# A change to a kernel

A Trainium2 kernel in raw Bass. Each change is traced through the code before it is run; then its result is given, and at the end why.

## The inputs

From the reference program:

~~~python
D_MODEL = 1024
BATCH = 1
SEQ = 2048
DEPTH = 2
DEC_BATCH = 8
DEC_SEQ = 1
PAST_LEN = 2048
PAGE_SIZE = 128
D_MIX = D_MODEL
A_HEADS = 8
A_KV_HEADS = 2
A_HEAD_DIM = 64
A_GROUP = A_HEADS // A_KV_HEADS
A_WIDTH = A_HEADS * A_HEAD_DIM
KV_WIDTH = A_KV_HEADS * A_HEAD_DIM
WINDOW = 128
BLOCK = 128
ROPE_THETA = 10000.0
B_WIDTH = D_MIX // 4
B_HEAD_DIM = 64
B_HEADS = B_WIDTH // B_HEAD_DIM
DECAY_LORA = 32
AAA_LORA = 32
B_SHIFT = 3 * B_WIDTH + DECAY_LORA + AAA_LORA
LNX_EPS = 1e-5 * 8 ** 2
C_WIDTH = D_MIX - A_WIDTH - B_WIDTH
C_BLOCKS = 4
C_BLOCK_DIM = C_WIDTH // C_BLOCKS
CONV_W = 4
LRU_C = 8.0
EPS = 1e-6
IN_SIZES = (A_WIDTH, KV_WIDTH, KV_WIDTH, A_WIDTH, B_SHIFT, B_WIDTH, C_WIDTH, C_WIDTH)
P_IN = sum(IN_SIZES)
IN_OFFSETS = tuple(int(o) for o in np.cumsum(IN_SIZES)[:-1])
B_OFFSETS = (B_WIDTH, 2 * B_WIDTH, 3 * B_WIDTH, 3 * B_WIDTH + DECAY_LORA)
kernel_name = "hymba_swa_rwkv7_rglru_step"
~~~

The reference program's inputs, by name, type and shape:

~~~text
x_prompt: float32 [1, 2048, 1024]
x_sample: float32 [8, 1, 1024]
c_prompt: float32 [1, 1024]
c_sample: float32 [8, 1024]
cache_swa_k: float32 [2, 8, 128, 2, 64]
cache_swa_v: float32 [2, 8, 128, 2, 64]
state_rwkv_shift: float32 [2, 8, 832]
state_rwkv_wkv: float32 [2, 8, 4, 64, 64]
state_lru_conv: float32 [2, 8, 3, 256]
state_lru_h: float32 [2, 8, 256]
norm_pre: float32 [2, 1024]
norm_post: float32 [2, 1024]
w_mod: float32 [2, 1024, 3072]
b_mod: float32 [2, 3072]
w_in: float32 [2, 1024, 2880]
w_out: float32 [2, 1024, 1024]
attn_sinks: float32 [2, 8]
rwkv_mu: float32 [2, 832]
rwkv_w0: float32 [2, 256]
rwkv_w_up: float32 [2, 32, 256]
rwkv_a0: float32 [2, 256]
rwkv_a_up: float32 [2, 32, 256]
rwkv_k_k: float32 [2, 256]
rwkv_k_a: float32 [2, 256]
rwkv_r_k: float32 [2, 4, 64]
rwkv_lnx_w: float32 [2, 256]
rwkv_lnx_b: float32 [2, 256]
lru_conv_w: float32 [2, 4, 256]
lru_conv_b: float32 [2, 256]
lru_gate_a_w: float32 [2, 4, 64, 64]
lru_gate_a_b: float32 [2, 256]
lru_gate_x_w: float32 [2, 4, 64, 64]
lru_gate_x_b: float32 [2, 256]
lru_lambda: float32 [2, 256]
~~~

## The kernel

This version passes the check below. Parts that the changes do not touch are left out, as marked.

~~~python
from contextlib import ExitStack
import numpy as np
import concourse.bass as bass
from concourse import mybir
ALU = mybir.AluOpType
ACT = mybir.ActivationFunctionType
F32 = mybir.dt.float32
BF16 = mybir.dt.bfloat16
AX_X = mybir.AxisListType.X
P = 128
D = 1024
KC = D // P
SEQ = 2048
NT = SEQ // P
DEPTH = 2
B = 8
HD = 64
HALF = HD // 2
HEADS = 8
KV = 2
CH = 64
NCH = P // CH
PAIRS = 2
U = PAIRS * NCH
# ... lines 25 to 44 left out
for _name, _n in (("ident", 128), ("ones", 128), ("mst", 128), ("ms", 128), ("mit", 128), ("reset", 256)):
# ... lines 46 to 51 left out
def DONE(n):
    return n + 2
def BEFORE(n):
    return n + 1
# ... lines 56 to 68 left out
def over(ap, axis, count):
    v = ap.unsqueeze(axis)
    shape = list(v.shape)
    shape[axis] = count
    return v.to_broadcast(shape)
TILE_SEMS = """x_squared x_root xn_ready xT_lo xT_hi hT_lo hT_hi
# ... lines 75 to 81 stand in the diff
 y_mm y_sums y_root yn_ready ynT_mm yB_ready ytm_ready
# ... lines 83 to 93 stand in the diff
ACT_STEPS = """root silu tw sig w kknorm gates lru_exps lru_root exp yroot oroot""".split()
DVE_STEPS = """sq ms h proj xs u kksq bonus_in skk vdiag bonus qrows s_new sr y neg ysq lru_t var pd h_new pt ys osq oms""".split()
SAMPLE_SEMS = ("pe", "act", "dve", "x_s", "in_small", "kv_in", "stored")
def AT(step, l):
# ... lines 98 to 101 left out
    [(C_GA + 128 * j, 128) for j in range(4)]
DGROUPS = ((C_R, 512, (0, 1, 2, 3)), (C_V, 448, (4, 5, 6, 7)), (C_Q, 512, (8, 9, 10, 11)), (C_XC, 384, (12, 13, 14)),
           (C_GB, 512, (15, 16, 17, 18)), (C_GA, 512, (19, 20, 21, 22)))
MODG = 3 * D // 512
# ... lines 106 to 114 stand in the diff
            return ctx.enter_context(nc.sbuf_tensor(name, shape, dt))
        def sem(name):
            return ctx.enter_context(nc.semaphore(name))
        Win = sb("w_in", [P, KC, PIN])
# ... lines 119 to 137 left out
        qk = sb("qk", [P, 640])
        rope = sb("rope", [P, 64])
# ... lines 140 to 144 left out
        RA = sb("RA", [P, 2048])
        RB = sb("RB", [P, 1024])
        small = sb("small", [P, 64])
        tw = sb("tw", [2 * LORA, P])
        W1 = sb("W1", [P, 4, 256])
        W2 = sb("W2", [P, 4, 256])
        Ep = sb("Ep", [P, 256])
# ... lines 152 to 157 stand in the diff
        RH = sb("RH", [P, PAIRS, HD])
        Ub = sb("Ub", [P, PAIRS, HD])
# ... lines 160 to 166 stand in the diff
        xsT = sb("xsT", [P, KC, B])
        sgw, cum, cx, Em = (W1[:, k, :] for k in range(4))
        Ex = cx
        NW = W1[:, 0:2, :].rearrange("p w (u c) -> p w u c", c=CH)
        kap, rti = KR[:, :, 0, :], KR[:, :, 1, :]
        bti, kti = BK[:, 0], BK[:, 1]
        half = [slice(0, HD), slice(HD, P)]
        av, kkv, kmod, tmp = (W2[:, k, :] for k in range(4))
# ... lines 175 to 177 left out
        G24 = G[:, 0, :].rearrange("p (u w c) -> p u w c", u=U, w=2)
        G3T = G[:, 1, 0:256].rearrange("p (u c) -> p u c", c=CH)
        xr = G[:, 0:2, :].rearrange("p a b -> p (a b)")
        ob = RA[:, 1024:2048]
        lu, lgr, lgi, lth, laa, la2 = (RA[:, 256 * k:256 * k + 256].rearrange("p (c t) -> p c t", c=2)
# ... lines 183 to 185 left out
        rot = RB[:, 0:640]
        s = {k: sem("s_" + k) for k in TILE_SEMS + list(TILE_STEPS)}
        smp = {k: sem("d_" + k) for k in SAMPLE_SEMS}
        L = {k: sem("l_" + k) for k in (
            "const", "prm", "win", "wout", "wmod0", "wmod1", "wmod2", "wmod3", "wmod4", "wmod5", "mod_mm", "modT_mm", "row_mm", "row_out", "silu_c", "mod_out", "gpc", "gp_mm",
            "gp_out", "sp1", "sp2", "sp3", "cleared", "settled", "padded", "cast", "state", "x_in", "rope_in", "xr_in", "y_out",
            "dve_t", "dve_x", "pool_t", "pool_x", "pool_w", "act_t", "dve_l", "act_l", "zeros", "layer_end", "dve_d")}
        at = [0]
# ... lines 194 to 216 left out
        dhp = Q[:, :, :].rearrange("p u c -> p (u c)").rearrange("p (k b) -> p k b", b=CG)
# ... lines 218 to 244 left out
        ident = con("ident")
        ones = con("ones")
        rowbuf = [hT[:, 0, 4 * b:4 * b + 4, :].rearrange("p k t -> p (k t)") for b in range(2)]
        PS = {k: ctx.enter_context(nc.psum_tensor(k, [P, 512], F32))
              for k in ("G0", "G1", "M0", "M1", "M2", "M3", "M4", "M5")}
        G0, G1, M0, M1, M2, M3, M4, M5 = PS["G0"], PS["G1"], PS["M0"], PS["M1"], PS["M2"], PS["M3"], PS["M4"], PS["M5"]
        HB = (M5, M2)
        block = ctx.enter_context(nc.Block())
        @block.sync
        def _(sp):
            sp.sem_inc(L["y_out"], 16)
            sp.sem_inc(L["state"], 16)
# ... lines 257 to 260 left out
            for l in range(DEPTH):
# ... lines 262 to 265 left out
                def load(i, n):
                    sp.dma_start(xa[:, :], rows(src, i)).then_inc(L["x_in"], 16)
                    sp.wait_ge(s["rope_ready"], BEFORE(n))
                    sp.dma_start(rope[:, :], d["rope"][i]).then_inc(L["rope_in"], 16)
# ... lines 270 to 276 left out
                if l == 0:
                    sp.wait_ge(L["mod_mm"], 24 - NWM + 1)
                    sp.dma_start(Win[:, :, :], d["w_in"][0]).then_inc(L["win"], 16)
                    sp.dma_start(Wout[:, :, :], d["w_out"][0]).then_inc(L["wout"], 16)
# ... lines 281 to 306 left out
                if l < DEPTH - 1:
# ... lines 308 to 310 left out
                    sp.dma_start(Wout[:, :, :], d["w_out"][l + 1]).then_inc(L["wout"], 16)
# ... lines 312 to 318 left out
        def _(pe):
            for name in PE_SEMS:
                pe.sem_inc(s[name], TILE_STEPS.get(name, 1))
# ... lines 322 to 337 left out
            with pe.Fori(0, DEPTH) as l:
# ... lines 339 to 369 left out
                def x_hi(m):
                    pe.wait_ge(s["hT_lo"], DONE(m))
# ... lines 372 to 374 left out
                def fill_rk(m, H):
                    pe.wait_ge(s["hT_hi"], DONE(m))
                    pe.wait_ge(s["gbc_out"], BEFORE(m))
# ... lines 378 to 380 left out
                def fill_vwk(m, H):
                    pe.wait_ge(s["yA_tm"], BEFORE(m))
# ... lines 383 to 386 left out
                def front(m):
                    pe.wait_ge(s["xs_ready"], DONE(m))
                    pe.wait_ge(s["pT1_dve"], BEFORE(m))
                    T(M1[:, 0:P], xs[:, 4, :])
                    T(M1[:, P:2 * P], xs[:, 5, :]).then_inc(s["vbT_mm"], 1)
                    pe.wait_ge(s["tw_ready"], DONE(m))
                    pe.wait_ge(s["pT1_act"], BEFORE(m))
                    for k in range(4):
                        last = mm(M0[:, P * k:P * k + P], lora[:, P * k:P * k + P], tw[:, :], start=True, stop=True)
                    last.then_inc(s["lora_mm"], 1)
                    pe.wait_ge(s["sq_ready"], DONE(m))
                    pe.wait_ge(s["ytm_ready"], BEFORE(m))
                    mm(M2[:, 0:256], ones, tmp, start=True, stop=True).then_inc(s["kksum_mm"], 1)
                def tile(n, b, ahead):
                    H, Hn = hT[:, b], hT[:, 1 - b]
                    pe.wait_ge(s["vwk_out"], DONE(n))
                    for j in range(2):
                        channels(G1[:, P * j:P * j + P], H, C_XC + P * j, P)
                    fill(G1[:, 2 * P:3 * P], H, C_VA, P, range(KC)).then_inc(s["xv_mm"], 1)
                    pe.wait_ge(s["rk_out"], DONE(n))
                    fill(G0, H, C_Q, 512, range(0, 6))
                    pe.wait_ge(s["conv_ready"], DONE(n))
                    for k in range(4):
                        last = mm(M3[:, P * k:P * k + P], gatew[:, k, :], lu[:, k % 2, :], start=True, stop=True)
                    last.then_inc(s["lru_mm"], 1)
                    fill(G0, H, C_Q, 512, range(6, KC)).then_inc(s["q_mm"], 1)
                    pe.wait_ge(s["bonus_in"], DONE(n))
                    pe.wait_ge(s["xv_out"], DONE(n))
                    mm(G1[:, 0:256], ones, bonv[:, :], start=True, stop=True).then_inc(s["bonus_mm"], 1)
                    pe.wait_ge(s["bd_ready"], DONE(n))
                    pe.wait_ge(s["a_ready"], DONE(n))
                    pe.wait_ge(s["vst_ready"], DONE(n))
                    pe.sem_inc(L["settled"], 1)
# ... lines 420 to 425 left out
                    pe.wait_ge(s["gates_ready"], DONE(n))
                    pe.wait_ge(s["o_ready"], BEFORE(n))
                    pe.sem_inc(L["settled"], 1)
# ... lines 429 to 436 left out
                    def squares(level):
                        pe.sem_inc(L["settled"], 1)
# ... lines 439 to 444 left out
                    def multiply(level):
# ... lines 446 to 449 left out
                        pe.sem_inc(L["settled"], 1)
# ... lines 451 to 456 left out
                    pe.wait_ge(s["ntn_ready"], DONE(n))
# ... lines 458 to 460 left out
                    pe.sem_inc(L["settled"], 1)
# ... lines 462 to 468 left out
                    pe.wait_ge(s["q_init"], DONE(n))
# ... lines 470 to 475 left out
                    pe.wait_ge(s["rope_ready"], DONE(n))
# ... lines 477 to 486 left out
                    def scores(j, ma, mb):
                        for m in (ma, mb):
                            mm(m[:, :].rearrange("p (c k) -> p c k", c=2), identb[:, :], over(mk[:, :], 1, 2),
# ... lines 490 to 499 left out
                    if ahead:
                        pe.wait_ge(s["q_out"], DONE(n))
# ... lines 502 to 514 left out
                    def right_side(m):
                        prev = S[:, m % 2]
                        pe.sem_inc(L["settled"], 1)
                        for p in range(PAIRS):
                            u = NCH * p + m
                            for r, o in zip(half, HB):
                                mm(o[r, HD * p:HD * p + HD], kap[r, u, :], prev[r, p, :], start=True, stop=False)
                            for r, o in zip(half, HB):
                                last = mm(o[r, HD * p:HD * p + HD], G24[r, u, 0, :], Vst[r, u, :], start=False, stop=True)
                        last.then_inc(s["rh_mm"], 1)
                    def solve(m):
                        pe.wait_ge(s["rh_ready"], STEP(n, m + 1, 2))
                        pe.sem_inc(L["settled"], 1)
                        for p in range(PAIRS):
                            u = NCH * p + m
                            for r, o in zip(half, HB):
                                last = mm(o[r, HD * p:HD * p + HD], Q[r, u, :], RH[r, p, :], start=True, stop=True)
                        last.then_inc(s["u_mm"], 1)
                    def next_state(m):
                        prev = S[:, m % 2]
                        pe.wait_ge(s["u_act"], STEP(n, m + 1, 2))
                        pe.sem_inc(L["settled"], 1)
                        for p in range(PAIRS):
                            u = NCH * p + m
                            c = slice(P + HD * p, P + HD * p + HD)
                            for r, o in zip(half, HB):
                                mm(o[r, c], ident[r, r], prev[r, p, :], start=True, stop=False)
                            for r, o in zip(half, HB):
                                mm(o[r, c], bkT[r, 0, u, :], Ub[r, p, :], start=False, stop=False)
                            for r, o in zip(half, HB):
                                mm(o[r, c], bkT[r, 1, u, :], Vst[r, u, :], start=False, stop=True)
                    def outputs(m):
                        prev = S[:, m % 2]
                        for p in range(PAIRS):
                            u = NCH * p + m
                            c = slice(256 + HD * u, 256 + HD * u + HD)
                            for r, o in zip(half, HB):
                                mm(o[r, c], rti[r, u, :], prev[r, p, :], start=True, stop=False)
                            for r, o in zip(half, HB):
                                mm(o[r, c], G3T[r, u, :], Ub[r, p, :], start=False, stop=False)
                            for r, o in zip(half, HB):
# ... lines 556 to 563 left out
                    if ahead:
# ... lines 565 to 567 left out
                    if ahead:
# ... lines 569 to 592 left out
                    if ahead:
# ... lines 594 to 599 left out
                    for u in range(U):
                        last = T(M3[0:HD, P * u:P * u + P], ytm[:, u, :])
                    last.then_inc(s["ynT_mm"], 1)
                    if ahead:
                        fill_vwk(n + 1, Hn)
                    pe.wait_ge(s["yC_ready"], DONE(n))
# ... lines 606 to 614 left out
                    if ahead:
                        front(n + 1)
                    project(1, M4).then_inc(s["o1_mm"], 1)
                x_lo(l * NT)
                x_hi(l * NT)
# ... lines 620 to 627 stand in the diff
                tile(l * NT + NT - 2, 0, True)
                tile(l * NT + NT - 1, 1, False)
                one = con("reset")[:, 1:2].to_broadcast([P, P])
                pe.wait_ge(s["o1_mm"], BEFORE((l + 1) * NT))
# ... lines 632 to 652 left out
                mm(M2[:, 0:16], ones, dq1[:, :], start=True, stop=True).then_inc(smp["pe"], 1)
# ... lines 654 to 661 left out
                pe.wait_ge(smp["act"], AT("kknorm", l))
                mm(M2[:, :], ones, dT1[:, 0:512], start=True, stop=True)
# ... lines 664 to 669 left out
                mm(M2[:, :], ones, dT1[:, 0:512], start=True, stop=True)
# ... lines 671 to 685 left out
                mm(M2[:, 0:64], Vnd[0:8, :], Pnd[0:8, :], start=True, stop=False, skip_group_check=True)
                for b in range(B):
                    last = mm(M2[:, 8 * b:8 * b + 8], Vc[:, b, :], PTd[:, 8 * b:8 * b + 8], start=False, stop=True,
# ... lines 689 to 702 left out
        def _(act):
            for name in ACT_SEMS:
                act.sem_inc(s[name], TILE_STEPS.get(name, 1))
            A = nc.scalar.activation
            link = Link(act, L["act_t"], 1)
            act.wait_ge(L["const"], 48)
            A(cT[:, :, :], cT[:, :, :], ACT.Silu).then_inc(L["silu_c"], 1)
            A(identb[:, :], ident, ACT.Copy).then_inc(L["cast"], 1)
            A(mkprev[:, :, :], RB[:, 0:256].rearrange("p (a b) -> p a b", a=2), ACT.Copy).then_inc(L["cast"], 1)
            A(mk[:, P:2 * P], RB[:, 256:384], ACT.Copy).then_inc(L["cast"], 1)
            with act.Fori(0, DEPTH) as l:
                act.wait_ge(s["o1_mm"], BEFORE(l * NT))
# ... lines 715 to 733 left out
                def x_square(m):
                    act.wait_ge(L["x_in"], (m + 1) * 16)
                    act.wait_ge(s["rope_ready"], BEFORE(m))
                    A(RB[:, :], xa[:, :], ACT.Square, accum_out=small[:, 0:1]).then_inc(s["x_squared"], 1)
                def h_lo(m, H):
# ... lines 739 to 742 left out
                    last.then_inc(s["hT_lo"], 1)
                def copy_rk(m):
                    act.wait_ge(s["rk_mm"], DONE(m))
                    act.wait_ge(s["carried"], BEFORE(m))
                    A(pB[:, 0:4, 1:P + 1], G0[:, :].rearrange("p (c t) -> p c t", c=4), ACT.Copy).then_inc(s["rk_out"], 1)
                def copy_vwk(m):
                    act.wait_ge(s["vwk_mm"], DONE(m))
                    A(pB[:, 4:6, 1:P + 1], G1[:, 0:256].rearrange("p (c t) -> p c t", c=2), ACT.Copy)
                    A(pB[0:64, 6, 1:P + 1], G1[0:64, 256:384], ACT.Copy).then_inc(s["pB_ready"], 1)
                    A(qk[:, 512:640], G1[:, 384:512], ACT.Copy).then_inc(s["vwk_out"], 1)
                def low_rank(m):
                    act.wait_ge(s["xs_ready"], DONE(m))
                    A(tw[0:32, :], xs[0:32, 6, :], ACT.Tanh)
                    A(tw[32:64, :], xs[32:64, 6, :], ACT.Copy).then_inc(s["tw_ready"], 1)
# ... lines 757 to 762 stand in the diff
                    for p in range(PAIRS):
# ... lines 764 to 769 stand in the diff
                    A(Ex, cx, ACT.Exp, scale=-DECAY).then_inc(s["exps_ready"], 1)
                def tile(n, b, ahead):
                    act.wait_ge(s["xv_mm"], DONE(n))
                    act.wait_ge(s["conv_ready"], BEFORE(n))
                    A(xcb[:, :, 3:P + 3], G1[:, 0:256].rearrange("p (c t) -> p c t", c=2), ACT.Copy)
                    act.wait_ge(s["window_moved"], BEFORE(n))
                    A(Vt[:, 1, :], G1[:, 256:384], ACT.Copy).then_inc(s["xv_out"], 1)
                    act.wait_ge(s["lru_mm"], DONE(n))
# ... lines 778 to 780 left out
                    last.then_inc(s["gates_ready"], 1)
                    act.wait_ge(s["gates_ready"], DONE(n))
                    act.wait_ge(s["q_mm"], DONE(n))
                    A(qk[:, 0:512], G0[:, :], ACT.Copy).then_inc(s["q_out"], 1)
                    def power(level):
                        act.wait_ge(s["inv_mm"], STEP(n, level, 5))
                        if level == 1:
                            act.wait_ge(s["q_init"], DONE(n))
# ... lines 789 to 791 left out
                        A(NW[half[0], w:], M0[half[0], 256 * w:512].rearrange("p (w u c) -> p w u c", u=U, c=CH),
# ... lines 793 to 795 left out
                    for r, m in zip(half, (M3, M4)):
# ... lines 797 to 800 left out
                    for c in range(2):
                        A(lth[:, c, :], lgr[:, c, :], ACT.Tanh, scale=spc[:, 11, c:c + 1])
                        last = A(laa[:, c, :], lgr[:, c, :], ACT.Exp, scale=spc[:, 9, c:c + 1])
                    link.start(n)
                    link(last)
                    link.end()
                    A(la2, laa, ACT.Square).then_inc(s["lru_exps"], 1)
                    power(3)
# ... lines 809 to 814 stand in the diff
                    act.wait_ge(s["ga_mm"], DONE(n))
                    A(stB[:, :], G1[:, :], ACT.Copy).then_inc(s["ga_copied"], 1)
                    power(5)
                    def exps(j, ma, mb, neg, es, done):
# ... lines 819 to 826 left out
                    def solved(m):
                        act.wait_ge(s["u_mm"], STEP(n, m + 1, 2))
                        for r, o in zip(half, HB):
# ... lines 830 to 832 left out
                    if ahead:
# ... lines 834 to 844 left out
                    act.wait_ge(s["o1_mm"], BEFORE(n))
                    A(yT[:, 4:8, :], G0[:, :].rearrange("p (c t) -> p c t", c=4), ACT.Silu).then_inc(s["gbc_out"], 1)
                    if ahead:
# ... lines 848 to 850 left out
                    if ahead:
# ... lines 852 to 855 left out
                    if ahead:
# ... lines 857 to 869 left out
                A(dr2[:, :], dr1[:, :], ACT.Sqrt).then_inc(smp["act"], 1)
# ... lines 871 to 883 left out
                A(dkk[:, :], M2[:, 0:16], ACT.Sqrt).then_inc(smp["act"], 1)
                act.wait_ge(smp["pe"], AT("lru_mm", l))
# ... lines 886 to 894 left out
                act.wait_ge(smp["dve"], AT("lru_t", l))
                A(dth[:, :, :], dth[:, :, :], ACT.Sqrt, scale=-1.0).then_inc(smp["act"], 1)
# ... lines 897 to 901 left out
                A(dq2[:, :], dq1[:, :], ACT.Sqrt).then_inc(smp["act"], 1)
                act.wait_ge(smp["dve"], AT("oms", l))
                A(dr2[:, :], dr1[:, :], ACT.Sqrt).then_inc(smp["act"], 1)
        @block.gpsimd
        def _(pool):
            for name in POOL_SEMS:
                pool.sem_inc(s[name], 1)
# ... lines 909 to 917 stand in the diff
                    xlink.start(m)
                    pool.wait_ge(s["x_squared"], DONE(m))
                    pool.sem_inc(L["pool_w"], 1)
# ... lines 921 to 948 stand in the diff
        @block.vector
        def _(dve):
            for name in DVE_SEMS:
                dve.sem_inc(s[name], TILE_STEPS.get(name, 1))
            tt, stt, ts = nc.vector.tensor_tensor, nc.vector.scalar_tensor_tensor, nc.vector.tensor_scalar
            cp, red, rcp, ms = nc.vector.tensor_copy, nc.vector.tensor_reduce, nc.vector.reciprocal, nc.vector.memset
# ... lines 955 to 960 stand in the diff
            ms(xs[:, :, :], 0.0).then_inc(L["cleared"], 1)
            dve.wait_ge(L["cleared"], 1)
            dve.wait_ge(L["cast"], 3)
            link = Link(dve, L["dve_t"], DVE_T)
            front = Link(dve, L["dve_x"], DVE_X)
            ll = Link(dve, L["dve_l"], DVE_L)
            dl = Link(dve, L["dve_d"], DVE_D)
            dve.sem_inc(L["layer_end"], 1)
            with dve.Fori(0, DEPTH) as l:
# ... lines 970 to 972 left out
                cp(cpad[:, :, 0:1 + B], cT[:, :, :]).then_inc(L["padded"], 1)
# ... lines 974 to 981 left out
                cp(mk[:, 0:P], mkprev[:, 0, :]).then_inc(L["zeros"], 1)
                dve.wait_ge(L["zeros"], l + 1)
                dve.wait_ge(L["prm"], (l + 1) * 48)
                for g in range(MODG):
                    dve.wait_ge(L["mod_mm"], l * 24 + 4 * (g + 1))
                    cp(rowbuf[g % 2], (G0, G1)[g % 2][:, :]).then_inc(L["row_out"], 1)
                dve.wait_ge(L["modT_mm"], l + 1)
                ll(tt(mod[:, :, :], M0[:, 0:216].rearrange("p (q b) -> p q b", q=24), over(par("bmod"), 2, 9), ALU.add))
                ll(ts(gs[:, :, :], mod[:, 8:16, :], 1.0, None, ALU.add))
                tt(gs[:, :, :], gs[:, :, :], over(par("npre"), 2, 9), ALU.mult).then_inc(L["mod_out"], 1)
                tt(gpc[:, :, :], mod[:, 16:24, :], over(par("npost"), 2, 9), ALU.mult).then_inc(L["gpc"], 1)
                dve.wait_ge(L["gp_mm"], l + 1)
                ts(gp[:, 0:512], M1[:, :], ROOT_D, None, ALU.mult)
                ts(gp[:, 512:1024], M2[:, :], ROOT_D, None, ALU.mult).then_inc(L["gp_out"], 1)
                lam = par("lam")
                ll(ts(spc[:, 10, :], lam, -1.0, None, ALU.mult))
                tt(spc[:, 0, :], lam, spc[:, 10, :], ALU.max).then_inc(L["sp1"], 1)
                dve.wait_ge(L["sp2"], 2 * l + 1)
                ll(ts(spc[:, 2, :], spc[:, 1, :], 1.0, None, ALU.add))
                ll(ts(spc[:, 3, :], spc[:, 2, :], -1.0, None, ALU.add))
                ts(spc[:, 4, :], spc[:, 3, :], 0.0, None, ALU.is_equal).then_inc(L["sp3"], 1)
                dve.wait_ge(L["sp3"], 2 * l + 1)
                ll(tt(spc[:, 3, :], spc[:, 3, :], spc[:, 4, :], ALU.add))
                ll(rcp(spc[:, 6, :], spc[:, 3, :]))
# ... lines 1006 to 1010 left out
                ll(ts(spc[:, 8, :], spc[:, 10, :], 0.0, None, ALU.max))
                ll(tt(spc[:, 8, :], spc[:, 8, :], spc[:, 6, :], ALU.add))
                ts(spc[:, 11, :], spc[:, 8, :], LRU_C, None, ALU.mult)
                ts(spc[:, 9, :], spc[:, 8, :], -LRU_C, None, ALU.mult).then_inc(L["sp3"], 1)
                dve.wait_ge(L["sp3"], 2 * l + 2)
                ll.end()
                def x_mean(m):
                    front.start(m)
                    dve.wait_ge(s["x_root"], DONE(m))
                    ts(xa[:, :], xa[:, :], small[:, 7:8], ROOT_D, ALU.mult, ALU.mult).then_inc(s["xn_ready"], 1)
                def h_hi(m, H):
                    dve.wait_ge(s["xT_hi"], DONE(m))
                    for k in range(4, 8):
                        last = ts(H[:, k, :], G0[:, P * (k - 4):P * (k - 4) + P], gs[:, k, 0:1], mod[:, k, 0:1],
# ... lines 1025 to 1030 left out
                v4 = lambda t: t.rearrange("p (u c) -> p u c", c=CH)
                def token_shift(m):
                    dve.wait_ge(s["pB_ready"], DONE(m))
                    dve.wait_ge(s["bonus_out"], BEFORE(m))
                    tt(xs[:, 0:6, :], pB[:, 0:6, 0:P], pB[:, 0:6, 1:P + 1], ALU.subtract)
                    front(tt(xs[0:64, 6, :], pB[0:64, 6, 0:P], pB[0:64, 6, 1:P + 1], ALU.subtract))
                    front(tt(xs[:, :, :], xs[:, :, :], over(par("mu"), 2, P), ALU.mult))
                    tt(xs[:, 0:6, :], xs[:, 0:6, :], pB[:, 0:6, 1:P + 1], ALU.add)
                    tt(xs[0:64, 6, :], xs[0:64, 6, :], pB[0:64, 6, 1:P + 1], ALU.add).then_inc(s["xs_ready"], 1)
                    dve.wait_ge(s["xs_ready"], DONE(m))
                    cp(pB[:, :, 0:1], pB[:, :, P:P + 1]).then_inc(s["carried"], 1)
                    dve.wait_ge(s["y_mm"], BEFORE(m))
# ... lines 1043 to 1058 stand in the diff
                    tt(bonv[:, :], bonv[:, :], kmod, ALU.mult).then_inc(s["bonus_in"], 1)
                    dve.wait_ge(s["exps_ready"], DONE(m))
                    tt(kap, v4(kkv), v4(Ex), ALU.mult)
                    tt(bti, v4(av), v4(Em), ALU.mult)
                    tt(kti, v4(kmod), v4(Em), ALU.mult)
                    tt(rti, v4(xsr), v4(Ep[:, :]), ALU.mult).then_inc(s["bd_ready"], 1)
                    front.end()
                def tile(n, b, ahead):
                    link.start(n)
# ... lines 1068 to 1070 left out
                    for m in range(NCH):
                        for h in range(2):
                            last = cp(vv[HD * h:HD * h + HD, :, m, :], mv[CH * m:CH * m + CH, :, h, :])
                    last.then_inc(s["vst_ready"], 1)
                    dve.wait_ge(s["xv_out"], DONE(n))
                    cw, cb = par("cw"), par("cb")
                    for c in range(2):
                        last = ts(lu[:, c, :], xcb[:, c, 0:P], cw[:, c:c + 1], cb[:, c:c + 1], ALU.mult, ALU.add)
                    link(last)
                    for t in range(1, 4):
# ... lines 1081 to 1083 left out
                        link(last)
                    cp(xcb[:, :, 0:3], xcb[:, :, P:P + 3]).then_inc(s["conv_ready"], 1)
                    dve.wait_ge(s["bonus_mm"], DONE(n))
                    tt(bonv[:, :], G1[:, 0:256], xsv, ALU.mult).then_inc(s["bonus_out"], 1)
                    dve.wait_ge(s["gA_mm"], DONE(n))
                    o = CST["mst"][0]
                    later = cst[:, o:o + 512]
                    for r, m in zip(half, (M0, M1)):
# ... lines 1092 to 1101 stand in the diff
                        mask = later[r, :].rearrange("p (w c) -> p w c", w=2)[:, :, r]
                        last = tt(G24[r], m[r, :].rearrange("p (u w c) -> p u w c", w=2, c=CH), over(mask, 1, U), ALU.mult)
                    last.then_inc(s["g_ready"], 1)
                    def power_T(level):
                        dve.wait_ge(s["inv_mm"], STEP(n, level, 5))
                        if level == 1:
                            dve.wait_ge(s["q_init"], DONE(n))
# ... lines 1109 to 1111 left out
                        cp(NW[half[1], w:], M1[half[1], 256 * w:512].rearrange("p (w u c) -> p w u c", u=U, c=CH))\
                            .then_inc(s["inv_dve"], 1)
                    def product(level):
                        dve.wait_ge(s["q_mm5"], STEP(n, level, 5))
                        for r, m in zip(half, HB):
                            last = tt(Q[r, :, :], Q[r, :, :], m[r, 256:512].rearrange("p (u c) -> p u c", c=CH), ALU.add)
                        last.then_inc(s["q_dve"], 1)
                    power_T(1)
                    dve.wait_ge(s["gC_mm"], DONE(n))
                    for r, m in zip(half, HB):
# ... lines 1122 to 1138 stand in the diff
                    power_T(3)
                    dve.wait_ge(s["lru_exps"], DONE(n))
                    stt(lth, la2, 1.0, lth, ALU.add, ALU.mult).then_inc(s["lru_t"], 1)
                    product(3)
                    power_T(4)
                    dve.wait_ge(s["lru_root"], DONE(n))
                    ts(lth[:, :, 0:1], lth[:, :, 0:1], flag[:, 0:1], None, ALU.max)
                    link(tt(la2, lgi, lu, ALU.mult))
                    tt(la2, la2, lth, ALU.mult)
                    link(ms(flag[:, :], 0.0))
# ... lines 1149 to 1152 left out
                    link(last)
                    cp(hcar[:, :].unsqueeze(2), lh[:, :, P - 1:P])
                    power_T(5)
                    def maxima(j, ma, mb, ready, neg):
# ... lines 1157 to 1160 left out
                        link(last)
                        m4, sk = small[:, 8 + 4 * j:12 + 4 * j], par("sink")[:, 4 * j:4 * j + 4]
                        link(stt(m4, m4, SCALE, sk, ALU.mult, ALU.max))
                        ts(small[:, 16 + 4 * j:20 + 4 * j], m4, -1.0, None, ALU.mult)
                        tt(small[:, 32 + 4 * j:36 + 4 * j], sk, m4, ALU.subtract).then_inc(neg, 1)
                    if ahead:
# ... lines 1167 to 1169 left out
                    def rhs(m):
                        dve.wait_ge(s["rh_mm"], STEP(n, m + 1, 2))
                        for r, o in zip(half, HB):
                            last = ts(RH[r, :, :], o[r, 0:P].rearrange("p (a b) -> p a b", a=2), -1.0, None, ALU.mult)
                        last.then_inc(s["rh_ready"], 1)
                    def state(m, ready, value):
                        dve.wait_ge(ready, value)
                        pend = Ep[:, :].rearrange("p (a t) -> p a t", a=2)[:, :, CH * m + CH - 1:CH * m + CH]
                        for r, o in zip(half, HB):
                            last = tt(S[r, (m + 1) % 2, :, :], o[r, P:2 * P].rearrange("p (a b) -> p a b", a=2),
                                      pend[r].to_broadcast([HD, 2, HD]), ALU.mult)
                        last.then_inc(s["s_ready"], 1)
                    if ahead:
# ... lines 1183 to 1186 left out
                    cp(PT[:, 1, :, :], M4[:, :].rearrange("p (k q) -> p k q", k=4)).then_inc(s["pT0_dve"], 1)
# ... lines 1188 to 1190 left out
                    cp(PT[:, 1, :, :], M1[:, :].rearrange("p (k q) -> p k q", k=4)).then_inc(s["pT1_dve"], 1)
                    state(1, s["y_mm"], DONE(n))
                    y3 = [o[r, 256:512].rearrange("p (u v) -> p u v", v=HD) for r, o in zip(half, HB)]
                    for r, y in zip(half, y3):
                        last = red(small[r, 48:52], y, AX_X, ALU.add)
                    link(last)
                    link(ts(small[:, 48:52], small[:, 48:52], -1.0 / HD, None, ALU.mult))
                    for r, y in zip(half, y3):
                        last = tt(ytm[r], y, over(small[r, 48:52], 2, HD), ALU.add)
                    last.then_inc(s["ytm_ready"], 1)
                    dve.wait_ge(s["ytm_ready"], DONE(n))
                    link(tt(Q[:, :, :], ytm, ytm, ALU.mult))
                    red(small[:, 52:56], Q[:, :, :], AX_X, ALU.add).then_inc(s["y_sums"], 1)
                    dve.wait_ge(s["exp1"], DONE(n))
                    link(tt(small[:, 24:32], small[:, 24:32], small[:, 40:48], ALU.add))
                    link(rcp(small[:, 24:32], small[:, 24:32]))
                    dve.wait_ge(s["y_root"], DONE(n))
                    stt(ytm[:, :, :], ytm[:, :, :], float(HD) ** 0.5, over(small[:, 56:60], 2, HD), ALU.mult, ALU.mult)\
                        .then_inc(s["yn_ready"], 1)
                    dve.wait_ge(s["pv_mm"], DONE(n))
                    link(tt(stA[:, :].rearrange("p (k v) -> p k v", v=HD), G1[:, :].rearrange("p (k v) -> p k v", v=HD),
                            over(small[:, 24:32], 2, HD), ALU.mult))
                    dve.wait_ge(s["ga_out"], DONE(n))
                    tt(stA[:, :], stA[:, :], stB[:, :], ALU.mult).then_inc(s["yA_tm"], 1)
                    cp(kT[:, 0:P], kT[:, P:2 * P])
                    cp(Vt[:, 0, :], Vt[:, 1, :])
                    cp(mk[:, 0:P], mkprev[:, 1, :]).then_inc(s["window_moved"], 1)
                    dve.wait_ge(s["gbc_out"], DONE(n))
                    tt(yT[:, 6:8, :], yT[:, 6:8, :], lh[:, :, :], ALU.mult).then_inc(s["yC_ready"], 1)
                    dve.wait_ge(s["ynT_mm"], DONE(n))
                    yb = Ep
                    for h in range(2):
                        last = cp(yb[HD * h:HD * h + HD, :].rearrange("p (u t) -> p u t", t=CH),
                                  M3[0:HD, :].rearrange("p (u k) -> p u k", k=P)[:, :, CH * h:CH * h + CH])
                    link(last)
                    for p in range(PAIRS):
                        last = ts(yb[:, P * p:P * p + P], yb[:, P * p:P * p + P], par("lnw")[:, p:p + 1],
                                  par("lnb")[:, p:p + 1], ALU.mult, ALU.add)
                    link(last)
                    link(tt(yb[:, :], yb[:, :], bonv[:, :], ALU.add))
                    tt(yT[:, 4:6, :], yT[:, 4:6, :], yb[:, :].rearrange("p (c t) -> p c t", c=2), ALU.mult)\
                        .then_inc(s["yB_ready"], 1)
                    if ahead:
                        token_shift(n + 1)
                        operands(n + 1)
                    dve.wait_ge(s["o_root"], DONE(n))
                    stt(ob[:, 0:512], M5[:, :], small[:, 60:61], gp[:, 0:512], ALU.mult, ALU.mult)
                    link(stt(ob[:, 512:1024], M4[:, :], small[:, 60:61], gp[:, 512:1024], ALU.mult, ALU.mult))
                    dve.wait_ge(L["xr_in"], (n + 1) * 16)
                    tt(ob, ob, xr, ALU.add).then_inc(s["o_ready"], 1)
                    link.end()
# ... lines 1242 to 1250 left out
                dve.wait_ge(s["o_ready"], BEFORE((l + 1) * NT))
# ... lines 1252 to 1259 left out
                signal(ts(dr1[:, :], M0[:, 0:B], 1.0 / D, EPS, ALU.mult, ALU.add), "ms")
                dve.wait_ge(smp["act"], AT("root", l))
                dl(rcp(dr2[:, :], dr2[:, :]))
                dl(tt(dh[:, :, :], xsT[:, :, :], over(dr2[:, :], 1, KC), ALU.mult))
                dl(tt(dh[:, :, :], dh[:, :, :], gs[:, :, 1:1 + B], ALU.mult))
                signal(tt(dh[:, :, :], dh[:, :, :], mod[:, 0:8, 1:1 + B], ALU.add), "h")
                for g, (_, width, _) in enumerate(DGROUPS):
                    dve.wait_ge(L["row_mm"], l * (ROWS - MODG) + (g + 1))
                    cp(rowbuf[g % 2][:, 0:width], (G0, G1)[g % 2][:, 0:width]).then_inc(L["row_out"], 1)
# ... lines 1269 to 1271 left out
                cp(pj[0:64, 6, :], M1[0:64, 6 * B:7 * B])
# ... lines 1273 to 1293 left out
                dve.wait_ge(smp["act"], AT("kknorm", l))
# ... lines 1295 to 1339 left out
                dve.wait_ge(smp["act"], AT("lru_exps", l))
# ... lines 1341 to 1349 left out
                dve.wait_ge(smp["act"], AT("lru_root", l))
# ... lines 1351 to 1374 left out
                for h in range(2):
                    dve.wait_ge(L["row_mm"], l * (ROWS - MODG) + (len(DGROUPS) + h + 1))
                    cp(rowbuf[h], (G0, G1)[h][:, :]).then_inc(L["row_out"], 1)
# ... lines 1378 to 1390 left out
def _lay_out(inp):
# ... lines 1392 to 1441 left out
    same = (i[:, None] // CH) == (i[None, :] // CH)
    ident = np.eye(P, dtype=f)
# ... lines 1444 to 1494 left out
~~~

## The check

Each version is built for the chip and then run in the instruction-level simulator with its race detector on. The run must end, and the outputs must be finite and agree with the reference within bounds. A version can fail by a data race, a semaphore race, a deadlock, NaN or inf, wrong values, a read of memory that it has not written, or a refusal by the build. The simulator fills memory that was never written with NaN and refuses most reads of bytes that still belong to an earlier tile.

## Change 1, to the kernel above

~~~diff
--- before.py
+++ after.py
@@ -75,7 +75,7 @@
  rk_mm vwk_mm rk_out vwk_out pB_ready q_mm q_out xs_ready carried tw_ready lora_mm vbT_mm vst_ready
  sq_ready kksum_mm sgw_ready a_ready cum_ready exps_ready bonus_in bd_ready bonus_mm bonus_out
  gA_mm gB_mm gC_mm ntn_ready q_init g_ready gC_ready btT_mm bt_out
- xv_mm xv_out conv_ready lru_mm gates_ready lru_exps lru_t lru_root yC_ready kk_floor kk_root
+ xv_mm xv_out conv_ready lru_mm gates_ready lru_exps lru_t lru_root yC_ready kknorm
  gbc_mm gbc_out ga_mm ga_copied ga_out
  rope_ready qT_mm qT_ready kT_ready
  s0_mm s1_mm neg0 neg1 es0 es1 exp0 exp1 pT0_mm pT1_mm pT0_act pT0_dve pT1_act pT1_dve pv_mm yA_tm yAT_mm yA_ready window_moved
@@ -83,11 +83,11 @@
  s_mm o0_mm o1_mm o_squared o_root o_ready""".split()
 TILE_STEPS = {"inv_mm": 5, "inv_act": 5, "inv_dve": 5, "q_mm5": 5, "q_dve": 5, "rh_ready": 2, "rh_mm": 2, "u_mm": 2,
               "u_act": 2, "s_ready": 2}
-ACT_SEMS = """hT_lo x_squared rk_out vwk_out pB_ready q_out xv_out tw_ready sgw_ready a_ready
+ACT_SEMS = """kknorm lru_root hT_lo x_squared rk_out vwk_out pB_ready q_out xv_out tw_ready sgw_ready a_ready
  exps_ready gbc_out inv_act bt_out gates_ready lru_exps qT_ready kT_ready ga_copied ga_out es0 es1 exp0 exp1
  u_act pT0_act pT1_act yA_ready o_squared""".split()
 PE_SEMS = [k for k in TILE_SEMS + list(TILE_STEPS) if k.endswith("_mm") or k in ("xT_lo", "xT_hi", "q_mm5")]
-POOL_SEMS = "x_root kk_root lru_root y_root o_root".split()
+POOL_SEMS = "rope_ready q_init x_root y_root o_root".split()
 DVE_SEMS = [k for k in TILE_SEMS + list(TILE_STEPS) if k not in PE_SEMS + ACT_SEMS + POOL_SEMS]
 PE_STEPS = """ssq_mm proj_mm perm_mm lora_mm kk_mm lru_mm bonus_mm sa_mm vb_mm sr_mm s_mm mean_mm var_mm pt_mm pv_mm o_mm
  ossq_mm""".split()
@@ -106,9 +106,9 @@
 CG = 32
 NWM = 6
 ROWS = MODG + len(DGROUPS) + 2
-DVE_X = 9
-POOL_T = 3
-DVE_T, DVE_L, DVE_D = 23, 14, 50
+DVE_X = 11
+POOL_T = 5
+DVE_T, DVE_L, DVE_D = 21, 14, 50
 def program(nc, d):
     with ExitStack() as ctx:
         def sb(name, shape, dt=F32):
@@ -152,6 +152,7 @@
         KR = sb("kr", [P, U, 2, CH])
         BK = sb("bk", [P, 2, U, CH])
         nstrict = sb("nstrict", [P, 2, CH])
+        eye = sb("eye", [P, CH])
         Vst = sb("Vst", [P, U, HD])
         G = sb("G", [P, 2, 512])
         Q = sb("Q", [P, U, CH])
@@ -160,7 +161,7 @@
         S = sb("S", [P, 2, PAIRS, HD])
         bonv = sb("bonv", [P, 256])
         lh = sb("lh", [P, 2, P])
-        expo = sb("expo", [P, 2])
+        expo = sb("expo", [P, 1])
         xcb = sb("xcb", [P, 2, P + 3])
         hcar = sb("hcar", [P, 2])
         flag = sb("flag", [P, 1])
@@ -620,8 +621,8 @@
                 pe.wait_ge(L["win"], (l + 1) * 16)
                 fill_rk(l * NT, hT[:, 0])
                 fill_vwk(l * NT, hT[:, 0])
+                pe.wait_ge(L["wout"], (l + 1) * 16)
                 front(l * NT)
-                pe.wait_ge(L["wout"], (l + 1) * 16)
                 with pe.Fori(0, NT // 2 - 1) as i:
                     tile(l * NT + 2 * i, 0, True)
                     tile(l * NT + 2 * i + 1, 1, True)
@@ -757,6 +758,7 @@
                 def decays(m):
                     act.wait_ge(s["lora_mm"], DONE(m))
                     act.wait_ge(s["y_mm"], BEFORE(m))
+                    act.wait_ge(s["ynT_mm"], BEFORE(m))
                     for p in range(PAIRS):
                         last = A(sgw[:, P * p:P * p + P], M0[:, P * p:P * p + P], ACT.Sigmoid, bias=par("w0")[:, p:p + 1])
                     last.then_inc(s["sgw_ready"], 1)
@@ -764,6 +766,8 @@
                         last = A(av[:, P * p:P * p + P], M0[:, 256 + P * p:256 + P * p + P], ACT.Sigmoid,
                                  bias=par("a0")[:, p:p + 1])
                     last.then_inc(s["a_ready"], 1)
+                    act.wait_ge(s["kksum_mm"], DONE(m))
+                    A(kkv, M2[:, 0:256], ACT.Sqrt).then_inc(s["kknorm"], 1)
                     act.wait_ge(s["cum_ready"], DONE(m))
                     A(Em, cum, ACT.Exp, scale=DECAY)
                     A(Ep[:, :], cum, ACT.Exp, scale=-DECAY)
@@ -809,6 +813,8 @@
                     act.wait_ge(s["qT_mm"], DONE(n))
                     A(kT[:, P:2 * P], M3[:, 0:P], ACT.Copy).then_inc(s["kT_ready"], 1)
                     A(qT[:, :, :], M4[:, :].rearrange("p (c t) -> p c t", c=4), ACT.Copy).then_inc(s["qT_ready"], 1)
+                    act.wait_ge(s["lru_t"], DONE(n))
+                    A(lth, lth, ACT.Sqrt).then_inc(s["lru_root"], 1)
                     power(4)
                     if ahead:
                         x_square(n + 1)
@@ -909,9 +915,8 @@
             tt, ts = nc.gpsimd.tensor_tensor, nc.gpsimd.tensor_scalar
             link = Link(pool, L["pool_t"], POOL_T)
             xlink = Link(pool, L["pool_x"], 1)
-            minus, plus = expo[:, 0:1], expo[:, 1:2]
-            nc.gpsimd.memset(minus, -0.5)
-            nc.gpsimd.memset(plus, 0.5).then_inc(L["pool_w"], 1)
+            minus = expo[:, 0:1]
+            nc.gpsimd.memset(minus, -0.5).then_inc(L["pool_w"], 1)
             pool.wait_ge(L["pool_w"], 1)
             with pool.Fori(0, DEPTH) as l:
                 def x_root(m):
@@ -921,28 +926,35 @@
                     xlink(ts(small[:, 1:2], small[:, 0:1], D * EPS, None, ALU.add))
                     tt(small[:, 7:8], small[:, 1:2], minus, ALU.pow).then_inc(s["x_root"], 1)
                     xlink.end()
-                def kk_root(m):
-                    pool.wait_ge(s["kk_floor"], DONE(m))
-                    tt(kkv, kkv, minus.to_broadcast([P, 256]), ALU.pow).then_inc(s["kk_root"], 1)
                 def tile(n, ahead):
                     link.start(n)
-                    pool.wait_ge(s["lru_t"], DONE(n))
-                    tt(lth, lth, over(plus, 1, 2).to_broadcast([P, 2, P]), ALU.pow).then_inc(s["lru_root"], 1)
+                    pool.wait_ge(s["q_out"], DONE(n))
+                    pool.wait_ge(s["vwk_out"], DONE(n))
+                    pool.wait_ge(L["rope_in"], (n + 1) * 16)
+                    q4 = qk[:, :].rearrange("p (h a f) -> p h a f", a=2, f=HALF)
+                    r4 = rot.rearrange("p (h a f) -> p h a f", a=2, f=HALF)
+                    tt(r4[:, :, 0, :], q4[:, :, 1, :], over(rope[:, 32:64], 1, 10), ALU.mult)
+                    link(tt(r4[:, :, 1, :], q4[:, :, 0, :], over(rope[:, 32:64], 1, 10), ALU.mult))
+                    link(tt(qk[:, :].rearrange("p (h f) -> p h f", f=HALF),
+                            qk[:, :].rearrange("p (h f) -> p h f", f=HALF), over(rope[:, 0:32], 1, 20), ALU.mult))
+                    tt(q4[:, :, 0, :], q4[:, :, 0, :], r4[:, :, 0, :], ALU.subtract)
+                    tt(q4[:, :, 1, :], q4[:, :, 1, :], r4[:, :, 1, :], ALU.add).then_inc(s["rope_ready"], 1)
+                    pool.wait_ge(s["rope_ready"], DONE(n))
+                    pool.wait_ge(s["ntn_ready"], DONE(n))
+                    tt(Q[:, :, :], NW[:, 0], over(eye[:, :], 1, U), ALU.add).then_inc(s["q_init"], 1)
                     if ahead:
                         x_root(n + 1)
                     pool.wait_ge(s["y_sums"], DONE(n))
                     pool.sem_inc(L["pool_w"], 1)
                     link(ts(small[:, 56:60], small[:, 52:56], HD * LNX_EPS, None, ALU.add))
                     tt(small[:, 56:60], small[:, 56:60], minus.to_broadcast([P, 4]), ALU.pow).then_inc(s["y_root"], 1)
-                    if ahead:
-                        kk_root(n + 1)
                     pool.wait_ge(s["o_squared"], DONE(n))
                     link(tt(small[:, 5:6], small[:, 3:4], small[:, 4:5], ALU.add))
+                    pool.sem_inc(L["pool_w"], 1)
                     link(ts(small[:, 5:6], small[:, 5:6], D * EPS, None, ALU.add))
                     tt(small[:, 60:61], small[:, 5:6], minus, ALU.pow).then_inc(s["o_root"], 1)
                     link.end()
                 x_root(l * NT)
-                kk_root(l * NT)
                 with pool.Fori(0, NT - 1) as i:
                     tile(l * NT + i, True)
                 tile(l * NT + NT - 1, False)
@@ -955,6 +967,7 @@
             dve.wait_ge(L["const"], 48)
             red(fold[:, :], ident.rearrange("p (j b) -> p b j", j=4), AX_X, ALU.add)
             for r in half:
+                cp(eye[r, :], ident[r, r])
                 for w, name in enumerate(("mst", "ms")):
                     ts(nstrict[r, w, :], con(name)[r, r], -1.0, None, ALU.mult)
             ms(pB[:, :, :], 0.0)
@@ -1043,16 +1056,15 @@
                     front(tt(v3(kkr), xs[:, 2:4, :], over(par("kk"), 2, P), ALU.mult))
                     tt(tmp, kkr, kkr, ALU.mult).then_inc(s["sq_ready"], 1)
                 def operands(m):
-                    dve.wait_ge(s["kksum_mm"], DONE(m))
-                    dve.wait_ge(s["ynT_mm"], BEFORE(m))
-                    ts(kkv, M2[:, 0:256], 1e-24, None, ALU.max).then_inc(s["kk_floor"], 1)
                     dve.wait_ge(s["sgw_ready"], DONE(m))
                     front(nc.vector.tensor_tensor_scan(cum, con("reset"), sgw, 0.0, ALU.mult, ALU.add))
                     tt(cx, cum, sgw, ALU.subtract).then_inc(s["cum_ready"], 1)
                     dve.wait_ge(s["a_ready"], DONE(m))
                     front(stt(v3(kmod), v3(av), -1.0, over(par("ka"), 2, P), ALU.add, ALU.mult))
                     front(stt(kmod, kmod, 1.0, xsk, ALU.add, ALU.mult))
-                    dve.wait_ge(s["kk_root"], DONE(m))
+                    dve.wait_ge(s["kknorm"], DONE(m))
+                    front(ts(kkv, kkv, 1e-12, None, ALU.max))
+                    front(rcp(kkv, kkv))
                     front(tt(kkv, kkr, kkv, ALU.mult))
                     front(tt(av, av, kkv, ALU.mult))
                     front(tt(v3(bonv[:, :]), xs[:, 0:2, :], over(par("rk"), 2, P), ALU.mult))
@@ -1092,10 +1104,6 @@
                         last = tt(NW[r], m[r, :].rearrange("p (w u c) -> p w u c", w=2, c=CH), over(nstrict[r], 2, U),
                                   ALU.mult)
                     last.then_inc(s["ntn_ready"], 1)
-                    dve.wait_ge(s["ntn_ready"], DONE(n))
-                    for r in half:
-                        last = tt(Q[r, :, :], NW[r, 0], over(ident[r, r], 1, U), ALU.add)
-                    last.then_inc(s["q_init"], 1)
                     dve.wait_ge(s["o_ready"], BEFORE(n))
                     dve.wait_ge(s["gB_mm"], DONE(n))
                     for r, m in zip(half, (M3, M4)):
@@ -1122,17 +1130,6 @@
                         last = tt(G3T[r], m[r, 0:256].rearrange("p (u c) -> p u c", c=CH), over(con("mit")[r, r], 1, U),
                                   ALU.mult)
                     last.then_inc(s["gC_ready"], 1)
-                    dve.wait_ge(s["q_out"], DONE(n))
-                    dve.wait_ge(s["vwk_out"], DONE(n))
-                    dve.wait_ge(L["rope_in"], (n + 1) * 16)
-                    q4 = qk[:, :].rearrange("p (h a f) -> p h a f", a=2, f=HALF)
-                    r4 = rot.rearrange("p (h a f) -> p h a f", a=2, f=HALF)
-                    tt(r4[:, :, 0, :], q4[:, :, 1, :], over(rope[:, 32:64], 1, 10), ALU.mult)
-                    link(tt(r4[:, :, 1, :], q4[:, :, 0, :], over(rope[:, 32:64], 1, 10), ALU.mult))
-                    link(tt(qk[:, :].rearrange("p (h f) -> p h f", f=HALF),
-                            qk[:, :].rearrange("p (h f) -> p h f", f=HALF), over(rope[:, 0:32], 1, 20), ALU.mult))
-                    tt(q4[:, :, 0, :], q4[:, :, 0, :], r4[:, :, 0, :], ALU.subtract)
-                    tt(q4[:, :, 1, :], q4[:, :, 1, :], r4[:, :, 1, :], ALU.add).then_inc(s["rope_ready"], 1)
                     product(1)
                     power_T(2)
                     product(2)
~~~

### Trace

1. Hunks in order.
 - Semaphores: `kk_floor` and `kk_root` go, `kknorm` comes. `kknorm` and `lru_root` belong to act, `rope_ready` and `q_init` to pool.
 - `DVE_X` 9→11, `POOL_T` 3→5, `DVE_T` 23→21.
 - New SBUF `eye` [P,64]; `expo` shrinks to [P,1].
 - PE: the `wout` wait moves ahead of `front(l * NT)`.
 - act `decays`: a `ynT_mm` wait, and a Sqrt from M2 into `kkv`.
 - act `tile`: Sqrt on `lth`.
 - pool: `kk_root` and the `lth` power are dropped. Rope (qk, rot, rope) and q_init (NW, eye, Q) are added, plus one bare `pool_w` increment.
 - DVE: writes `eye`; loses the floor, q_init and rope; gains `max` and `rcp` on `kkv`.

2. Link counts. `operands` gains `front(ts(kkv...))` and `front(rcp(...))`: 9+2=11. Rope's two `link(` calls leave DVE: 23-2=21. Pool per tile: two in rope, one before `y_root`, two before `o_root`, so 5. All three constants agree.

3. Initial increments. `DVE_SEMS` is computed by exclusion, so `rope_ready`, `q_init` and `lru_root` each get their 1 from exactly one engine. `BEFORE(0)=1` is met by it and `DONE(0)=2` after the first trip; for the last tile, n=31, DONE is 33. `ynT_mm` ends in `_mm` and is seeded by PE. The only value wait on `pool_w` is `>= 1`, before the loop, and only the memset can meet it; the later bare increments follow in program order.

4. `kknorm`. Could act read M2 too early, or PE overwrite it? Act waits `kksum_mm` DONE(m). PE issues that matmul after `ytm_ready` BEFORE(m), so DVE has finished with the old M2. DVE waits `kknorm` before computing `kkv`, and `bd_ready` comes later on DVE; PE waits `bd_ready` DONE(n) before the chunk work that reuses M2. No other engine is shown on that bank meanwhile, which is what the Trainium skill's PSUM page asks, per bank and quadrant.

5. Overwriting `kkv` (W2 slot 1), which may overlap `ytm`. Before, DVE waited `ynT_mm` BEFORE(m) ahead of that write. Act now has that wait at the head of `decays`; for m=1 it needs 2, the end of tile 0's transposes. `lora_mm` for m comes later in PE order than tile m-1's `ynT_mm`, so the wait cannot block. DVE writes `kmod` and `av` only after `a_ready`, which follows act's wait. The previous tile's `kkv` readers on DVE precede its `xs_ready`, which leads through `tw_ready` and `lora_mm` to act.

6. Values. max(sqrt(s),1e-12) then reciprocal equals max(s,1e-24)^-0.5. The sum of squares is nonnegative; zero gives 1e-12 and no inf. `lth` before its root is (1+a²)·tanh of a nonnegative product, so Sqrt replaces power 0.5 with a valid argument. The ScalarE page's error of tens of ULP is small.

7. Does act's `lru_t` wait form a cycle? DVE reaches `lru_t` after `power_T(3)` and `lru_exps`. Act has issued `lru_exps` and `power(3)` by then. Level 3 needs no `power(4)`. DVE's `lru_root` wait comes after `power_T(4)`, which needs `inv_mm` level 4, fed by level 3 copies. Act also waits `qT_mm` first, needing `rope_ready` from pool; pool needs `q_out`, which act issues before `power(1)`. No cycle appears in the printed order.

8. Pool blocks on rope before q_init. `q_out(n)` needs `q_mm`, before PE's chunk matmuls. `rope_in` (n+1)*16 needs SP's second DMA in `load`, gated by `rope_ready` BEFORE(n), the previous tile. `vwk_out(n)` comes from the preceding tile or the prologue. `ntn_ready` on DVE needs gA work only. At n=0 and n=31 the chain is the same; only `x_root` is skipped at the end.

9. RB under `rot`. `x_square(n)` writes RB before `x_squared`, which pool waited in `x_root(n)` one tile earlier; `x_square(n+1)` waits `rope_ready` for n, after the last rot reader. In-place `qk`: the link after the second multiply covers both reads, and the link after the third orders the subtract and add. Each Q7 core serves its own partitions in order and an instruction completes only when all cores have, so the increment on the last add covers the subtract. All operands are SBUF.

10. q_init. `eye[r, :]` takes `ident[r, r]`, 64×64 per half, matching the removed add. It is written before the DVE loop, and pool's `ntn_ready` wait follows it. `NW[:, 0]` could be overwritten while pool reads, but `power(1)` and `power_T(1)` both wait `q_init`. The old contents of Q (squares) were last read by the reduction carrying `y_sums(n-1)`, which pool waited. Sample use of Q on DVE precedes the next layer's `ntn_ready`.

11. What did the DVE rope imply that pool's does not? It came after `g_ready` and `gC_ready` on DVE, so PE's `rope_ready` wait also meant DVE had finished M3/M4. Now rope can finish before DVE reads gB from M3/M4, and `qT_mm` writes those banks. Is that open? Act copies from (M3, M4) before `qT_mm`, evidently the `btT_mm` result, so PE reuses the banks for that first; PE's squaring needs `inv_dve`, issued after `g_ready`. Levels at PE 470 to 475 would carry the order, but those lines and the `btT_mm` waits are left out. The printed lines show no failure.

12. kT and Vt: rope no longer follows `window_moved`, yet act waits `window_moved` BEFORE(n) early in the tile, before the `kT` write. That closes it.

13. `wout` earlier: SP issues Wout directly after Win for layer 0, and for layer 1 within layer 0's SP body, without need of the new layer's `front`. PE had to pass this wait anyway. No block. `eye` adds 256 bytes per partition, a small growth.

14. Weighing. Counts, ownership, values and most reuse orders close. The riskiest access is `qT_mm` into M3/M4 against DVE's gB read, closed as far as visible by the act copy from those banks ahead of the `qT_mm` wait and by `inv_dve` following `g_ready`. The forecast is a pass, with a data race as the residual risk.

Verdict before the run: it passes the check (chance of passing: 77 in 100).

### Result

The version passed the check. It also gave the right result on a Trainium2 chip.

## Why change 1 passed

A near version failed with a data race:

~~~text
RaceCondition: Serialization hazard (Pool instruction with Q7 core 4 reading SBUF partitions 64-79 then Pool instruction with Q7 core 0 reading SBUF partitions 64-79): the earlier instruction is Pool instruction #13 and engine Pool is only synchronized with Pool instructions through #11 when the current instruction issues; two Q7 cores both reading, or both writing, the same 16 SBUF partitions at the same time can corrupt data and hang the Pool engine (seen on trn2 hardware). Make the Pool engine wait for the earlier instruction's completion before it issues the current one.
Earlier instruction:
[cut]
~~~

From that version to this one:

~~~diff
--- before.py
+++ after.py
@@ -153,4 +153,5 @@
         BK = sb("bk", [P, 2, U, CH])
         nstrict = sb("nstrict", [P, 2, CH])
+        eye = sb("eye", [P, CH])
         Vst = sb("Vst", [P, U, HD])
         G = sb("G", [P, 2, 512])
@@ -621,6 +622,6 @@
                 fill_rk(l * NT, hT[:, 0])
                 fill_vwk(l * NT, hT[:, 0])
+                pe.wait_ge(L["wout"], (l + 1) * 16)
                 front(l * NT)
-                pe.wait_ge(L["wout"], (l + 1) * 16)
                 with pe.Fori(0, NT // 2 - 1) as i:
                     tile(l * NT + 2 * i, 0, True)
@@ -939,8 +940,7 @@
                     tt(q4[:, :, 0, :], q4[:, :, 0, :], r4[:, :, 0, :], ALU.subtract)
                     tt(q4[:, :, 1, :], q4[:, :, 1, :], r4[:, :, 1, :], ALU.add).then_inc(s["rope_ready"], 1)
+                    pool.wait_ge(s["rope_ready"], DONE(n))
                     pool.wait_ge(s["ntn_ready"], DONE(n))
-                    for r in half:
-                        last = tt(Q[r, :, :], NW[r, 0], over(ident[r, r], 1, U), ALU.add)
-                    last.then_inc(s["q_init"], 1)
+                    tt(Q[:, :, :], NW[:, 0], over(eye[:, :], 1, U), ALU.add).then_inc(s["q_init"], 1)
                     if ahead:
                         x_root(n + 1)
@@ -951,4 +951,5 @@
                     pool.wait_ge(s["o_squared"], DONE(n))
                     link(tt(small[:, 5:6], small[:, 3:4], small[:, 4:5], ALU.add))
+                    pool.sem_inc(L["pool_w"], 1)
                     link(ts(small[:, 5:6], small[:, 5:6], D * EPS, None, ALU.add))
                     tt(small[:, 60:61], small[:, 5:6], minus, ALU.pow).then_inc(s["o_root"], 1)
@@ -967,4 +968,5 @@
             red(fold[:, :], ident.rearrange("p (j b) -> p b j", j=4), AX_X, ALU.add)
             for r in half:
+                cp(eye[r, :], ident[r, r])
                 for w, name in enumerate(("mst", "ms")):
                     ts(nstrict[r, w, :], con(name)[r, r], -1.0, None, ALU.mult)
~~~

The place where this change could most easily break is the new Pool work that builds `Q`. The removed Vector code worked half by half with `ident[r, r]`. The near version kept that loop on Pool, directly behind the rope instructions.

The settled rule is that Q7 cores are counted from the operand's start partition. In the half starting at 64, core 0 reads partitions 64-79, while a full-width rope instruction reads them with core 4. The message names exactly these cores and partitions. With Pool synchronized only through #11, #13 is likely the final `qk` add: the last rope `link` covers the third multiply, and the subtract and add follow it.

Two things hold here. `pool.wait_ge(s["rope_ready"], DONE(n))` waits for the rope's end. `tt(Q[:, :, :], NW[:, 0], over(eye[:, :], 1, U), ALU.add)` starts at partition 0, so each core keeps its own 16 partitions against the neighbouring full-width Pool instructions, including the following `x_root`. `eye` makes this possible because the two diagonal blocks of `ident` lie in different columns; `cp(eye[r, :], ident[r, r])` aligns them. Which of the two suffices alone was not run.

The trace in hindsight. The forecast was right, but no step tested the start-partition rule that sank the near version. Step 10 checked the values of `eye` and the order of the accesses to `eye`, `NW` and `Q`, but no start partition, and step 9 relied on "its own partitions" without asking where each operand starts.

Step 8 is false in "needs gA work only": before `ntn_ready`, Vector also passes waits on `xv_out` and `bonus_mm`, with no cycle shown.

The counts recompute: 11, 21 and 5 links, `DONE` 33 for n=31, 256 bytes for `eye`.

Step 11 rested on left-out lines ("evidently the `btT_mm` result"), as did step 13 for layer 1's `Wout` load. The pass settles for this run the doubts over M3/M4 reuse and over a cycle.

To carry over. When elementwise work moves to Pool, list each operand's start partition beside those of neighbouring Pool instructions. If a half starting at 64 follows or precedes a full-width one, look for a completion wait between them or a single full-width instruction.
